# A change to a kernel

A Trainium2 kernel in raw Bass. Each change is traced through the code before it is run; then its result is given, and at the end why.

## The inputs

From the reference program:

~~~python
D_MODEL = 1024
BATCH = 1
SEQ = 1024
DEPTH = 1
DEC_BATCH = 8
DEC_SEQ = 1
PAST_LEN = 8192
PAGE_SIZE = 128
MIX_WIDTH = D_MODEL
SB_WIDTH = MIX_WIDTH // 2
SSM_WIDTH = MIX_WIDTH - SB_WIDTH
SB_HEAD_DIM = 64
SB_HEADS = SB_WIDTH // SB_HEAD_DIM
SB_BIAS_INIT = -8.0
SSM_GROUP = 16
SSM_GROUPS = SSM_WIDTH // SSM_GROUP
SSM_STATE = 64
D_FF = 2816
N_MEM = 256
X_HEADS = 4
X_HEAD_DIM = D_MODEL // X_HEADS
Q_BLOCK = 128
EPS = 1e-6
DT_MIN = 0.001
DT_MAX = 0.1
A_RE_CLIP = -1e-4
kernel_name = 'hymba_stickbreak_s5_macaron_step'
F32 = jnp.float32
~~~

The reference program's inputs, by name, type and shape:

~~~text
x_prompt: float32 [1, 1024, 1024]
x_sample: float32 [8, 1, 1024]
cache_k: float32 [1, 640, 128, 8, 64]
cache_v: float32 [1, 640, 128, 8, 64]
state_ssm_re: float32 [1, 8, 32, 64]
state_ssm_im: float32 [1, 8, 32, 64]
cache_mem_k: float32 [1, 8, 256, 4, 256]
cache_mem_v: float32 [1, 8, 256, 4, 256]
page_table: int32 [8, 64]
mem_prompt: float32 [1, 256, 1024]
g_ffn1: float32 [1, 1024]
w_ffn1_gate: float32 [1, 1024, 2816]
w_ffn1_up: float32 [1, 1024, 2816]
w_ffn1_down: float32 [1, 2816, 1024]
g_mix: float32 [1, 1024]
w_in: float32 [1, 1024, 2048]
sb_bias: float32 [1, 8]
ssm_a_re: float32 [1, 32, 64]
ssm_a_im: float32 [1, 32, 64]
ssm_log_dt: float32 [1, 32]
ssm_b_re: float32 [1, 32, 64, 16]
ssm_b_im: float32 [1, 32, 64, 16]
ssm_c_re: float32 [1, 32, 16, 64]
ssm_c_im: float32 [1, 32, 16, 64]
ssm_d: float32 [1, 512]
w_glu: float32 [1, 512, 512]
b_glu: float32 [1, 512]
g_sb_out: float32 [1, 512]
g_ssm_out: float32 [1, 512]
w_out: float32 [1, 1024, 1024]
g_xattn: float32 [1, 1024]
g_mem: float32 [1, 1024]
w_xq: float32 [1, 1024, 1024]
w_xk: float32 [1, 1024, 1024]
w_xv: float32 [1, 1024, 1024]
w_xo: float32 [1, 1024, 1024]
g_ffn2: float32 [1, 1024]
w_ffn2_gate: float32 [1, 1024, 2816]
w_ffn2_up: float32 [1, 1024, 2816]
w_ffn2_down: float32 [1, 2816, 1024]
g_final: float32 [1024]
~~~

## The kernel

This version passes the check below. Parts that the changes do not touch are left out, as marked.

~~~python
import math
from contextlib import ExitStack
import concourse.bass as bass
from concourse import mybir
from concourse.alu_op_type import AluOpType as ALU
F32 = mybir.dt.float32
F32R = mybir.dt.float32r
I32 = mybir.dt.int32
ACT = mybir.ActivationFunctionType
AX = mybir.AxisListType
ds = bass.ds
P = 128
# ... lines 13 to 16 left out
NT = NP + NS
# ... lines 18 to 26 left out
class Stream:
# ... lines 28 to 32 left out
        self.landed = list(k.landed_ahead[name]) if self.begun else []
# ... lines 34 to 40 left out
    def load(self, eng, n, c, src, shape=None):
# ... lines 42 to 53 left out
    def hi(self, act, n, c, turn, free=None, used=None):
# ... lines 55 to 59 left out
    def lo(self, dve, n, c):
        dve.wait_ge(self.hi_done, n + 1)
        dve.tensor_tensor(self.k.wlo[c % W_RING][:, 0:self.width], self.slots[self.slot(n, c)][:, 0:self.width],
                          self.k.whi[c % W_RING][:, 0:self.width].bitcast(F32), ALU.subtract).then_inc(self.lo_done, 1)
# ... lines 64 to 76 left out
def three_passes(pe, out, whi, wlo, rhi, rlo, first, last):
    pe.matmul(out, whi, rhi, start=first, stop=False)
    pe.matmul(out, whi, rlo, start=False, stop=False)
    return pe.matmul(out, wlo, rhi, start=False, stop=last)
class Late:
    def __init__(self, k, name, tiles, src, gain, hi, lo, square=None, acc=None, root=None, mean=None, banks=(), blocks=KD,
                 first=1):
        self.k, self.tiles, self.src, self.gain, self.blocks, self.first_sums = k, tiles, src, gain, blocks, first
        self.has_root = root is not None
        self.hi_, self.lo_, self.square_, self.acc, self.root, self.mean_, self.banks = hi, lo, square, acc, root, mean, banks
        self.hi_done, self.lo_done, self.squared, self.added, self.summed, self.averaged, self.rooted, self.inverse = (
            k.sem(f"{name}_{s}") for s in ("hi_done", "lo_done", "squared", "added", "summed", "averaged", "rooted", "inverse"))
    def at(self, m):
        t, k = divmod(m, self.blocks)
        return (t, k) + tuple(self.tiles[t])
    def count(self):
        return len(self.tiles) * self.blocks
    def hi(self, act, m):
        t, k, t0, n = self.at(m)
        act.activation(self.hi_[:, k, t0:t0 + n], self.src(k, t0, n), ACT.Copy, scale=self.gain(k)).then_inc(self.hi_done, 1)
    def lo(self, v, m):
        t, k, t0, n = self.at(m)
        v.wait_ge(self.hi_done, m + 1)
        v.scalar_tensor_tensor(out=self.lo_[:, k, t0:t0 + n], in0=self.src(k, t0, n), scalar=self.gain(k),
                               in1=self.hi_[:, k, t0:t0 + n].bitcast(F32), op0=ALU.mult, op1=ALU.subtract).then_inc(self.lo_done, 1)
    def operand(self, pe, t, k):
        pe.wait_ge(self.lo_done, t * self.blocks + k + 1)
    def squares(self, act, t):
        t0, n = self.tiles[t]
        act.activation(self.acc[:, t, 0:n], self.src(0, t0, n), ACT.Square).then_inc(self.squared, 1)
        ring = self.square_.shape[1]
        for k in range(1, self.blocks):
            j = t * (self.blocks - 1) + k - 1
            if j >= ring:
                act.wait_ge(self.added, j - ring + 1)
            act.activation(self.square_[:, j % ring, 0:n], self.src(k, t0, n), ACT.Square).then_inc(self.squared, 1)
    def adds(self, v, t):
        n = self.tiles[t][1]
        ring = self.square_.shape[1]
        for k in range(1, self.blocks):
            j = t * (self.blocks - 1) + k - 1
            v.wait_ge(self.squared, t * self.blocks + k + 1)
            if k > 1:
                v.wait_ge(self.added, j)
            v.tensor_tensor(self.acc[:, t, 0:n], self.acc[:, t, 0:n], self.square_[:, j % ring, 0:n], ALU.add).then_inc(self.added, 1)
    def sums(self, pe, t):
        n = self.tiles[t][1]
        pe.wait_ge(self.added, (t + 1) * (self.blocks - 1))
        if t >= len(self.banks):
            pe.wait_ge(self.averaged, t - len(self.banks) + 1)
        pe.matmul(self.k.ps[self.banks[t % len(self.banks)]][:, 0:n], self.k.ones[:, :], self.acc[:, t, 0:n],
                  start=True, stop=True).then_inc(self.summed, 1)
    def roots(self, act, t):
        t0, n = self.tiles[t]
        act.wait_ge(self.summed, t + 1)
# ... lines 132 to 136 left out
        t0, n = self.tiles[t]
# ... lines 138 to 146 left out
        t0, n = self.tiles[t]
        return self.root[:, t0:t0 + n]
class Final:
# ... lines 150 to 155 left out
        self.k, self.tiles, self.acc, self.square = k, tiles, acc, square
# ... lines 157 to 165 left out
    def square_of(self, act, m):
        t, k = divmod(m, KD)
        t0, n = self.tiles[t]
        j = m - t - 1
        if k and j >= 2:
            act.wait_ge(self.added, j - 1)
        act.activation(self.square[:, j % 2, 0:n] if k else self.acc[:, t, 0:n], self.k.xT[:, k, t0:t0 + n], ACT.Square).then_inc(self.squared, 1)
    def gain_of(self, act, m):
        t, k = divmod(m, KD)
        t0, n = self.tiles[t]
        act.activation(self.scaled[:, k, t0:t0 + n], self.k.xT[:, k, t0:t0 + n], ACT.Copy,
                       scale=self.k.gains[:, 5, k:k + 1]).then_inc(self.gained, 1)
    def add_of(self, v, m):
# ... lines 179 to 181 left out
        if k:
            v.wait_ge(self.squared, m + 1)
            if k > 1:
                v.wait_ge(self.added, j)
            v.tensor_tensor(self.acc[:, t, 0:n], self.acc[:, t, 0:n], self.square[:, j % 2, 0:n], ALU.add).then_inc(self.added, 1)
    def sums(self, pe, g):
        b, m, p = self.GROUPS[g]
        pe.wait_ge(self.added, self.TILES_BEFORE[g] * (KD - 1))
# ... lines 190 to 193 left out
        i.then_inc(self.summed, 1)
    def roots(self, act, g):
        b, m, p = self.GROUPS[g]
        act.wait_ge(self.summed, g + 1)
# ... lines 198 to 264 left out
class Project:
    def __init__(self, k, name, count, src, hi, lo, tiles, banks, blocks=KD, late=None, more=(), operand=None):
        self.k, self.count, self.src, self.hi_, self.lo_, self.late, self.operand = k, count, src, hi, lo, late, operand
        self.tiles, self.banks, self.blocks = tiles, banks, blocks
        self.w = Stream(k, name, blocks * P, more)
        self.summed = k.sem(f"{name}_summed")
# ... lines 271 to 284 left out
    def credits_drain(self, eng):
        eng.sem_inc(self.drained, len(self.banks))
    def act(self, act, drain=None, ahead=True, beside=None):
        T = len(self.tiles)
        def hi(n, c, turn):
            self.w.hi(act, n, c, turn, self.summed, n * T + T)
        def step(n, c, turn):
            self.half = turn - 1
            if drain:
                for t, (t0, size) in enumerate(self.tiles):
                    act.wait_ge(self.summed, n * T + (t + 1 + W_RING * T))
# ... lines 296 to 304 left out
        at = (0, 6, 12) if self.late.count() > 15 else (0, 3, 6)
        return at.index(m) if m in at else None
# ... lines 307 to 334 left out
    def dve(self, v, drain=None, ahead=True, beside=None):
        T = len(self.tiles)
        def step(n, c, turn):
            if drain:
                for t, (t0, size) in enumerate(self.tiles):
                    if self.late and self.late.has_root and n == 0:
                        self.late.invert(v, t)
                    v.wait_ge(self.summed, n * T + (t + 1 + W_RING * T))
# ... lines 343 to 350 left out
    def pe(self, pe, beside=None):
        T = len(self.tiles)
        pe.sem_inc(self.summed, W_RING * T)
        def step(n, c, turn):
            self.w.ready(pe, n)
            for t, (t0, size) in enumerate(self.tiles):
# ... lines 357 to 366 left out
                i.then_inc(self.summed, 1)
# ... lines 368 to 386 left out
        b, at = divmod(t, self.PERIOD)
# ... lines 388 to 396 left out
        b, at = divmod(t - self.VALUES - (self.PERIOD - 1), self.PERIOD)
# ... lines 398 to 406 left out
class Decode:
# ... lines 408 to 411 left out
    def __init__(self, k, name):
# ... lines 413 to 438 left out
        self.sums = k.sem(f"{name}_sums")
# ... lines 440 to 512 left out
    def later_pages(self, v, b):
        v.wait_ge(self.sums, b + 1)
# ... lines 515 to 522 left out
    def log_weights(self, v, b):
        v.wait_ge(self.within, b + 1)
        v.tensor_tensor(self.zb[:, :], self.zb[:, :], self.k.ps[7][:, :], ALU.subtract).then_inc(self.logw, 1)
        v.wait_ge(self.logw, b * 2 + 1)
        v.wait_ge(self.later, b * 9 + 9)
        v.tensor_tensor(self.zb[:, :], self.zb[:, :], self.later_sb[:, :], ALU.subtract).then_inc(self.logw, 1)
# ... lines 529 to 559 left out
    def page_sums(self, pe, b):
# ... lines 561 to 563 left out
        pe.matmul(self.k.ps[7][:, :], self.k.ones[:, :], self.e[:, :], start=True, stop=True).then_inc(self.sums, 1)
# ... lines 565 to 587 left out
class LastKeys:
# ... lines 589 to 596 left out
        at = lambda name, shape, kb: k.nc.alloc_sbuf_tensor_at(name, shape, F32, offset=k.x_offset + kb * 1024)
# ... lines 598 to 605 left out
    def load(self, pool, late):
        pool.wait_ge(self.tables_in, 32)
        pool.wait_ge(late.squared, late.count())
# ... lines 609 to 630 left out
class LastWeights:
    PAGES = 64
    def __init__(self, k, z, zb, e, later, tri, bias, w, bank):
        self.k, self.z, self.zb, self.e, self.later_sb, self.tri, self.bias, self.w, self.bank = k, z, zb, e, later, tri, bias, w, bank
        self.tables_in, self.consts, self.biased, self.kept, self.softplus_done, self.sums, self.later, self.within, self.logw, self.done = (
            k.sem(f"lastw_{s}") for s in ("tables_in", "consts", "biased", "kept", "softplus", "sums", "later", "within", "logw", "done"))
# ... lines 637 to 645 left out
    def dve(self, v):
# ... lines 647 to 657 left out
        v.wait_ge(self.sums, 1)
# ... lines 659 to 663 left out
        v.tensor_tensor(self.zb[:, :], self.zb[:, :], bank[:, :], ALU.subtract).then_inc(self.logw, 1)
        v.wait_ge(self.logw, 1)
        v.wait_ge(self.later, 9)
        v.tensor_tensor(self.zb[:, :], self.zb[:, :], self.later_sb[:, :], ALU.subtract).then_inc(self.logw, 1)
# ... lines 668 to 677 left out
    def page_sums(self, pe):
        pe.wait_ge(self.softplus_done, 1)
        pe.matmul(self.k.ps[self.bank], self.k.ones[:, :], self.e[:, :], start=True, stop=True).then_inc(self.sums, 1)
# ... lines 681 to 684 left out
class Values:
# ... lines 686 to 717 left out
    def load(self, eng, parity, pages):
        for n in pages[parity::2]:
            if n >= self.VR:
                eng.wait_ge(self.v_used, n // 4 - self.VR // 4 + 1)
            page = eng.value_load(self.pages[0:1, n:n + 1], min_val=0, max_val=639)
            eng.dma_start(self.vt[:, n % self.VR], self.values[:, ds(page, 1), :]).then_inc(self.v_in[n % self.VR], 16)
# ... lines 724 to 749 left out
class Kernel:
# ... lines 751 to 755 left out
    def sem(self, name):
        return self.nc.alloc_semaphore(name=name)
    def at(self, name, shape, dt=F32):
        size = 4
        for n in shape[1:]:
            size *= n
        t = self.nc.alloc_sbuf_tensor_at(name, shape, dt, offset=self.cursor)
        self.cursor += (size + 31) // 32 * 32
        return t
    def persistent(self):
# ... lines 766 to 769 left out
        self.raw = self.at("raw", [P, RAW_RING, D])
        self.whi = [self.at(f"whi{s}", [P, D], F32R) for s in range(W_RING)]
        self.wlo = [self.at(f"wlo{s}", [P, D], F32R) for s in range(W_RING)]
# ... lines 773 to 779 left out
        self.ps = [self.psum[:, b * 512:(b + 1) * 512] for b in range(8)]
# ... lines 781 to 805 left out
        self.landed_ahead = {stage: [self.sem(f"{stage}_ahead{n}") for n in range(RAW_RING)] for stage in self.first_units}
        self.ws_dram = [scratch(f"ws{b}_scratch", [P, 512]) for b in range(NS - Timetable.WEIGHED_HERE)]
        self.weights_kept = self.sem("weights_kept")
    def load_ahead(self, sp, stage, n):
        sp.dma_start(self.raw[:, n, :].rearrange("p (k m) -> p k m", k=KD), self.first_units[stage][n]).then_inc(self.landed_ahead[stage][n], 16)
    def samples_ahead(self):
        nc, a, o, ps, place = self.nc, self.a, self.o, self.ps, self.place
        CH, RING, NFF, FB = 256, 5, FF // 256, FF // P
# ... lines 814 to 836 left out
        proj = place("a_proj", [NS, 2048], 24, ring=True)
# ... lines 838 to 875 left out
        at = {item: n for n, item in enumerate(order)}
# ... lines 877 to 884 left out
        landed = [self.sem(f"a_landed{r}") for r in range(RING)]
# ... lines 886 to 889 left out
        with nc.Block() as block:
            @block.sync
            def _(sp):
                sp.dma_start(xs[:, :], a["x_sample"]).then_inc(q["x_in"], 16)
                for n in range(len(units)):
                    if n >= RING:
                        sp.wait_ge(q["used"], n - RING + 1)
                    sp.dma_start(wide_view(n), units[n]).then_inc(landed[n % RING], 16)
# ... lines 898 to 948 left out
            def _(act):
# ... lines 950 to 954 left out
                def sample_root(j, src, ready, value):
                    act.wait_ge(q[ready], value)
                    act.activation(sq[:, :].rearrange("p (k m) -> p k m", k=KD), src, ACT.Square).then_inc(q["squared"], 1)
                    act.wait_ge(q["sums"], j + 1)
# ... lines 959 to 1018 left out
                def hi(m):
# ... lines 1020 to 1045 left out
            def _(v):
# ... lines 1047 to 1211 left out
                def normed(t):
                    part = slice(t * 512, (t + 1) * 512)
                    v.wait_ge(q["p_spread"], t + 1)
                    for k in range(KD + 1):
# ... lines 1216 to 1221 left out
                        if k:
# ... lines 1223 to 1225 left out
                            v.tensor_tensor(self.hlo[:, k - 1, part], scaled[:, (m - 1) % 2], self.hhi[:, k - 1, part].bitcast(F32),
                                            ALU.subtract).then_inc(q["p_lo"], 1)
# ... lines 1228 to 1235 left out
            def _(pe):
# ... lines 1237 to 1242 left out
                def sums(j):
                    pe.wait_ge(q["squared"], j + 1)
                    for k in range(KD):
                        i = mm(SUMS, self.ones[:, :], sq[:, k * NS:(k + 1) * NS], start=k == 0, stop=k == KD - 1)
                    i.then_inc(q["sums"], 1)
# ... lines 1248 to 1277 left out
                for c in range(NFF):
                    if c >= 2:
                        pe.wait_ge(q["acc_sb"], c - 1)
                    for j in range(2):
                        n = 2 * c + j
                        pe.wait_ge(landed[n % RING], 16 * (n // RING + 1))
# ... lines 1284 to 1310 left out
                for n in range(NFF):
                    pe.wait_ge(landed[(DOWN0 + n) % RING], 16 * ((DOWN0 + n) // RING + 1))
# ... lines 1313 to 1346 left out
                for c in range(8):
# ... lines 1348 to 1350 left out
                    pe.wait_ge(landed[n % RING], 16 * (n // RING + 1))
# ... lines 1352 to 1358 left out
    def ffn1(self):
        nc, a, ps = self.nc, self.a, self.ps
        self.cursor = self.arena
        name, tiles, gate, up, down = "ffn", PROMPT_TILES, a["w_ffn1_gate"], a["w_ffn1_up"], a["w_ffn1_down"]
        T, N, GROUPS, DOWNS, DR = 2, NP, FF // 256, 2 * KD, 2
# ... lines 1364 to 1366 left out
        ghi = self.at(f"{name}_ghi", [P, 2, N], F32R)
# ... lines 1368 to 1371 left out
        DOWN = (4, 5, 2, 3, 0, 1, 4, 5, 2, 3, 0, 1, 2, 3, 4, 5)
# ... lines 1373 to 1405 left out
        with nc.Block() as block:
# ... lines 1407 to 1436 left out
            def _(act):
                act.sem_inc(silu, T)
                w.hi(act, 0, 0, 1)
                w.hi(act, 1, 1, 1)
                def hi(n):
# ... lines 1442 to 1446 left out
                def g_hi_tile(i, f, t):
                    act.wait_ge(g_done, i * (2 * T) + (f * T + t + 1 + T))
                    act.wait_ge(down_ps, i * DOWNS + 1)
                    act.activation(ghi[:, f, t * 512:(t + 1) * 512], gt[:, t], ACT.Copy).then_inc(g_hi, 1)
# ... lines 1451 to 1459 left out
                for t in ticks:
# ... lines 1461 to 1465 left out
                    for n in split_in(t):
                        hi(n)
# ... lines 1468 to 1476 left out
            def _(v):
                w.credits_dve(v)
                v.sem_inc(g_done, T)
                v.sem_inc(g_lo, T)
                w.lo(v, 0, 0)
                w.lo(v, 1, 1)
# ... lines 1483 to 1487 left out
                def g_lo_tile(i, f, t):
                    v.wait_ge(g_hi, i * (2 * T) + (f * T + t + 1))
                    part = slice(t * 512, (t + 1) * 512)
                    v.tensor_tensor(glo[:, f, part], gt[:, t], ghi[:, f, part].bitcast(F32), ALU.subtract).then_inc(g_lo, 1)
# ... lines 1492 to 1500 left out
                def drain(i, m):
# ... lines 1502 to 1504 left out
                    v.scalar_tensor_tensor(out=x, in0=ps[DOWN[m]], scalar=0.5, in1=x, op0=ALU.mult,
                                           op1=ALU.add).then_inc(drained, 1)
                for t in ticks:
# ... lines 1508 to 1525 left out
                    for n in split_in(t):
                        w.lo(v, n, n % 6)
# ... lines 1528 to 1542 left out
            def _(pe):
                pe.sem_inc(down_ps, 1)
                def unit_tile(kind, i, f, t):
# ... lines 1546 to 1555 left out
                    for k in range(KD):
                        last = three_passes(pe, ps[bank], self.whi[n % 3][:, k * P:(k + 1) * P],
                                            self.wlo[n % 3][:, k * P:(k + 1) * P], hhi[:, k, t * 512:(t + 1) * 512],
                                            hlo[:, k, t * 512:(t + 1) * 512], k == 0, k == KD - 1)
                    last.then_inc(up_ps if is_up else gate_ps, 1)
                def down_tile(i, m):
# ... lines 1562 to 1568 left out
                    before = [x for x in range(m) if DOWN[x] == DOWN[m]]
                    if before:
                        pe.wait_ge(drained, i * DOWNS + before[-1] + 1)
                    elif DOWN[m] in GATE:
                        units_of_gate = min(2 * i + 3, 2 * GROUPS)
                        pe.wait_ge(silu, units_of_gate * T + DOWN[m] - GATE[0] + 1)
                    elif DOWN[m] in UP:
                        pe.wait_ge(g_done, i * (2 * T) + (T + DOWN[m] - UP[0] + 1 + T))
                    elif i:
                        pe.wait_ge(drained, (i - 1) * DOWNS + last_down(DOWN[m]) + 1)
                    for f in range(2):
                        j = three_passes(pe, ps[DOWN[m]], self.whi[(n0 + f) % 3][:, k * P:(k + 1) * P],
                                         self.wlo[(n0 + f) % 3][:, k * P:(k + 1) * P], ghi[:, f, t * 512:(t + 1) * 512],
# ... lines 1582 to 1605 left out
                for t in range(plan.TICKS, plan.TICKS + plan.PERIOD):
                    beside(t)
    def seven_operands(self, name):
        H, KH = NT // 2, KD // 2
        block = KH * H * 4 / 1024
        where = {"b11": (4, 5), "t2": (6, 7), "t3": (0, 1), "t4": (2, 12), "b21": (3, 8), "t1": (9, 13), "b22": (10, 11)}
# ... lines 1612 to 1631 stand in the diff
                    if j >= 3:
                        eng.wait_ge(added, j - 2)
                    eng.activation(square[:, j % 3, 0:size] if n else acc[:, t, 0:size], x[:, n, t0:t0 + size], ACT.Square).then_inc(squared, 1)
                k = n % KH
                if n < KH:
                    eng.activation(hi[B11][:, k], x[:, k, 0:H], ACT.Copy, scale=g(k)).then_inc(b11_hi, 1)
                    eng.activation(b12[:, k], x[:, k, H:NT], ACT.Copy, scale=g(k)).then_inc(b12_in, 1)
                else:
                    eng.wait_ge(t2_sum, k + 1)
                    eng.activation(hi[T2][:, k], total[T2][:, k], ACT.Copy).then_inc(t2_hi, 1)
            return beside
# ... lines 1643 to 1648 stand in the diff
                                           op1=ALU.add).then_inc(t2_sum, 1)
                    v.scalar_tensor_tensor(out=total[T3][:, k], in0=x[:, n, H:NT], scalar=g(n), in1=b12[:, k], op0=ALU.mult,
                                           op1=ALU.subtract).then_inc(t3_sum, 1)
                    v.wait_ge(t2_sum, k + 1)
                    v.scalar_tensor_tensor(out=total[T4][:, k], in0=x[:, n, 0:H], scalar=g(n), in1=total[T2][:, k], op0=ALU.mult,
                                           op1=ALU.subtract).then_inc(t4_sum, 1)
                    v.wait_ge(t2_hi, k + 1)
                    v.wait_ge(t4_sum, k + 1)
                    v.tensor_tensor(lo[T2][:, k], total[T2][:, k], hi[T2][:, k].bitcast(F32), ALU.subtract).then_inc(t2_lo, 1)
                for t, (t0, size) in enumerate(tiles):
                    j = 3 * (n - 1) + t
                    if n:
                        v.wait_ge(squared, 3 * n + t + 1)
                        if n > 1:
                            v.wait_ge(added, j - 2)
                        v.tensor_tensor(acc[:, t, 0:size], acc[:, t, 0:size], square[:, j % 3, 0:size], ALU.add).then_inc(added, 1)
                if n < KH:
                    v.wait_ge(b11_hi, k + 1)
                    v.scalar_tensor_tensor(out=lo[B11][:, k], in0=x[:, k, 0:H], scalar=g(k), in1=hi[B11][:, k].bitcast(F32), op0=ALU.mult,
                                           op1=ALU.subtract).then_inc(b11_lo, 1)
                    v.wait_ge(b12_in, k + 1)
                    v.scalar_tensor_tensor(out=total[T1][:, k], in0=x[:, k, 0:H], scalar=g(k), in1=b12[:, k], op0=ALU.mult,
                                           op1=ALU.subtract).then_inc(t1_sum, 1)
            return beside
        return act, dve
    def ffn_by_seven(self, name, gate, up, down, gain):
        a, ps = self.a, self.ps
        tiles = ALL_TILES
        T, N = len(tiles), NT
        GROUPS = FF // 256
        TILES_DOWN = KD * T
# ... lines 1680 to 1686 stand in the diff
        glo = self.at(f"{name}_glo", [P, 2, N], F32R)
        ghi_f = self.place(f"{name}_g_temp", [P, 2, N], arena_off)
        glo_f = self.place(f"{name}_g", [P, 2, N], arena_off + 8.0625)
        mean = self.place(f"{name}_mean", [P, T, 344], arena_off + 4.03125)
        root = self.at(f"{name}_root", [P, N])
# ... lines 1692 to 1698 stand in the diff
        final = Final(self, tiles, y_acc, y_square)
        landed = self.landed_ahead["ffn2"]
        b_hi, b_lo, raw_free, s_sum, w_hi, w_lo, product_ps, u_copied, combined, silu, g_hi, g_lo, \
            down_ps, added = (self.sem(f"{name}_{s}") for s in (
                "b_hi", "b_lo", "raw_free", "s_sum", "w_hi", "w_lo", "product_ps", "u_copied",
                "combined", "silu", "g_hi", "g_lo", "down_ps", "added"))
        DOWN = 3 * [6, 7, 2, 3, 4, 5] + 3 * [6, 7]
        X, Y, Z = (self.psum[:, b * 512:(b + 2) * 512].rearrange("p (a n) -> p a n", a=2)[:, :, 0:S] for b in (0, 2, 4))
        SLOT = [[X, Y, Z, Y, X, Z, Y], [X, Z, Y, Z, X, Y, Z]]
        cols = lambda x, half: x[:, half * H:(half + 1) * H].rearrange("p (a n) -> p a n", a=2)
# ... lines 1709 to 1715 stand in the diff
        SUM_FOR = [None, 3, 2, None, None, 1, 4]
        SUMS, FS = 8, ((1, 0), (0, 0), (1, 1), (0, 1))
        def gate_unit(wt, i, f):
            return wt.rearrange("(k p) n -> p k n", p=P)[:, :, ds(i * 256 + f * P, P)]
        def down_unit(i, f):
            return down.rearrange("(b p) n -> p b n", p=P)[:, ds(i * 2 + f, 1), :]
        def groups(eng, body):
            body(0, False)
            with eng.Fori(1, GROUPS - 1) as i:
# ... lines 1725 to 1729 left out
        with self.nc.Block() as block:
            @block.sync
            def _(sp):
                def pair(i, turn, unit, parts):
                    sp.wait_ge(raw_free, i * 3 + turn)
                    for f in range(2):
                        sp.dma_start(self.raw[:, f, :].rearrange("p (k m) -> p k m", k=parts), unit(f)).then_inc(landed[f], 16)
# ... lines 1737 to 1744 left out
            def _(act):
                def split(i, ph, o):
                    if SUM_FOR[o]:
                        act.wait_ge(s_sum, i * SUMS + 4 * ph + SUM_FOR[o])
                    else:
                        for r in range(2):
                            act.wait_ge(landed[r], i * 48 + 16 * ph + 16)
                    if ph == 0 and o in (2, 3, 4, 5):
                        if not is_first(i):
                            act.wait_ge(down_ps, i * TILES_DOWN)
                    elif ph == 0 and o in (0, 1):
                        if not is_first(i):
                            act.wait_ge(product_ps, i * OPS - (1 if o == 0 else 0))
                    else:
                        act.wait_ge(product_ps, i * OPS + (7 * ph + o - 5))
                    act.activation(half_slot(self.whi, 7 * ph + o), SOURCE[o], ACT.Copy).then_inc(w_hi, 1)
                def split_down(i, f):
# ... lines 1762 to 1768 stand in the diff
                    elif not is_first(i):
                        act.wait_ge(combined, i * COMBOS - (COMBOS - 17))
                    act.wait_ge(product_ps, i * OPS + 7 * ph + 1)
                    act.activation(u1[:, :, :], X, ACT.Copy).then_inc(u_copied, 1)
                def silu_of(i, n):
                    f, half = FS[n]
                    act.wait_ge(combined, i * COMBOS + (4, 6, 9, 11)[n])
                    act.activation(quarter(glo_f, f, half), quarter(glo_f, f, half), ACT.Silu).then_inc(silu, 1)
                def hi_of(i, n):
                    f, half = FS[n]
                    act.wait_ge(combined, i * COMBOS + (16, 19, 23, 26)[n])
                    act.activation(quarter(ghi, f, half), quarter(glo_f, f, half), ACT.Copy).then_inc(g_hi, 1)
                def mean_of(t):
                    n = tiles[t][1]
                    act.wait_ge(late.summed, t + 1)
                    act.activation(mean[:, t, 0:n], ps[(6, 7, 6)[t]][:, 0:n], ACT.Copy, scale=1.0 / D, bias=EPS).then_inc(late.averaged, 1)
# ... lines 1785 to 1792 stand in the diff
                mean_of(0)
                split(0, 0, 3)
                act.wait_ge(b_lo, KH)
                copy_first(0, 0)
                operand(B21, lambda k: x[:, KH + k, 0:H], lambda k: g(KH + k))
                split(0, 0, 4)
# ... lines 1799 to 1803 left out
                operand(T1, lambda k: total[T1][:, k])
                split(0, 0, 5)
                split(0, 0, 6)
                operand(B22, lambda k: x[:, KH + k, H:N], lambda k: g(KH + k))
                def body(i, last):
                    if not is_first(i):
                        for o in (2, 3, 4, 5):
                            split(i, 0, o)
                        copy_first(i, 0)
                        split(i, 0, 6)
                    split(i, 1, 0)
                    split(i, 1, 1)
                    silu_of(i, 0)
                    split(i, 1, 2)
                    silu_of(i, 1)
                    split(i, 1, 3)
                    silu_of(i, 2)
                    split(i, 1, 4)
                    split(i, 1, 5)
                    silu_of(i, 3)
                    copy_first(i, 1)
                    split(i, 1, 6)
# ... lines 1826 to 1831 left out
                    if not last:
                        split(i + 1, 0, 0)
                        split(i + 1, 0, 1)
                    else:
                        for m in range(TILES_DOWN):
                            act.wait_ge(added, i * TILES_DOWN + (m + 1))
# ... lines 1838 to 1841 left out
            @block.vector
            def _(v):
                def low(i, ph, o):
                    n = 7 * ph + o
                    v.wait_ge(w_hi, i * LOS + (n + 1))
                    ins = v.tensor_tensor(half_slot(self.wlo, n), SOURCE[o], half_slot(self.whi, n).bitcast(F32), ALU.subtract)
# ... lines 1848 to 1854 stand in the diff
                def sum1(i, ph):
                    for r in range(2):
                        v.wait_ge(landed[r], i * 48 + 16 * ph + 16)
                    v.tensor_tensor(s1[:, :], a21, a22, ALU.add).then_inc(s_sum, 1)
                def sum3(i, ph):
                    v.tensor_tensor(a21, a11, a21, ALU.subtract).then_inc(s_sum, 1)
                def sum2(i, ph):
                    v.wait_ge(s_sum, i * SUMS + 4 * ph + 1)
                    v.tensor_tensor(a11, s1[:, :], a11, ALU.subtract).then_inc(s_sum, 1)
                def sum4(i, ph):
                    v.wait_ge(s_sum, i * SUMS + 4 * ph + 3)
                    v.tensor_tensor(a12, a12, a11, ALU.subtract).then_inc(s_sum, 1)
                def begin(i, ph):
                    sum1(i, ph)
                    low(i, ph, 0)
                    sum3(i, ph)
                    sum2(i, ph)
                    low(i, ph, 1)
# ... lines 1873 to 1900 left out
                def c22(i, ph, base):
                    t = ghi_f if ph else glo_f
                    part(i, ph, 5)
                    combine(i, base, u2[:, :, :], u2[:, :, :], SLOT[ph][5], ALU.subtract)
                    combine(i, base + 1, quarter(t, 1, 1), u3[:, :, :], SLOT[ph][5], ALU.subtract)
# ... lines 1906 to 1911 left out
                def lo_of(i, n):
                    f, half = FS[n]
                    v.wait_ge(g_hi, i * 4 + n + 1)
                    v.tensor_tensor(quarter(glo, f, half), quarter(glo_f, f, half), quarter(ghi, f, half).bitcast(F32), ALU.subtract).then_inc(g_lo, 1)
                def drain(i, m):
                    t, k = divmod(m, KD)
                    t0, n = tiles[t]
                    y = x[:, k, t0:t0 + n]
# ... lines 1920 to 1927 stand in the diff
                    for k in range(KH):
# ... lines 1929 to 1941 stand in the diff
                second(0, 0, 1)
                scaled_lo(B21, 2, 0)
                low(0, 0, 4)
                third(0, 0, 2)
                operand_lo(T1, 3)
                low(0, 0, 5)
                sum4(0, 0)
                low(0, 0, 6)
# ... lines 1950 to 1953 left out
                def body(i, last):
                    if not is_first(i):
                        for o in (2, 3, 4, 5):
                            low(i, 0, o)
                        sum4(i, 0)
                        low(i, 0, 6)
# ... lines 1960 to 1965 left out
                    low(i, 1, 2)
                    c22(i, 0, 7)
                    low(i, 1, 3)
                    c12(i, 0, 10)
                    low(i, 1, 4)
                    low(i, 1, 5)
                    sum4(i, 1)
                    low(i, 1, 6)
# ... lines 1974 to 1997 left out
            def _(pe):
                def product(i, ph, j, free=None, count=0):
                    n = 7 * ph + j
                    start = is_first(i) and ph == 0
                    pe.wait_ge(w_lo, i * LOS + (n + 1))
                    if free is not None:
                        pe.wait_ge(free, count)
                    out, whi, wlo = SLOT[ph][j], half_slot(self.whi, n), half_slot(self.wlo, n)
                    for k in range(KH):
                        if start and j > 1:
                            pe.wait_ge(b_lo, KH * (j - 2) + k + 1)
                        for q in range(2):
                            last = three_passes(pe, out[:, q], whi[:, k * P:(k + 1) * P], wlo[:, k * P:(k + 1) * P],
                                                bhi[j][:, k, q * S:(q + 1) * S], blo[j][:, k, q * S:(q + 1) * S],
                                                k == 0, k == KH - 1)
                    last.then_inc(product_ps, 1)
                def square_sums(t):
# ... lines 2015 to 2017 left out
                    pe.matmul(ps[(6, 7, 6)[t]][:, 0:n], self.ones[:, :], acc[:, t, 0:n], start=True, stop=True).then_inc(late.summed, 1)
                def body(i, last):
# ... lines 2020 to 2025 left out
                    product(i, 0, 1, *(() if first else (added, i * TILES_DOWN - (TILES_DOWN - 18))))
# ... lines 2027 to 2040 left out
                    pe.wait_ge(w_lo, i * LOS + 16)
                    for m in range(TILES_DOWN):
# ... lines 2043 to 2046 left out
                        earlier = [y for y in range(m) if DOWN[y] == DOWN[m]]
                        if earlier:
                            pe.wait_ge(added, i * TILES_DOWN + (earlier[-1] + 1))
                        elif DOWN[m] in (2, 3):
                            pe.wait_ge(combined, i * COMBOS + 21)
                        elif DOWN[m] in (4, 5):
                            pe.wait_ge(combined, i * COMBOS + 24)
                        elif first:
                            pe.wait_ge(late.averaged, T)
# ... lines 2056 to 2063 stand in the diff
                final.pe(pe)
    def project_in(self):
        nc, a = self.nc, self.a
        self.cursor = self.arena
        self.qkvu = self.at("qkvu", [P, 16, NP])
        self.after_qkvu = self.cursor
        hhi = self.at("in_hhi", [P, KD, NP], F32R)
        hlo = self.at("in_hlo", [P, KD, NP], F32R)
        self.cursor = self.after_qkvu - 4 * 4096
        square, acc, mean = (self.at(f"in_{n}", [P, 2, 512]) for n in ("square", "acc", "mean"))
        root = self.place("in_root", [P, NP], 128)
        late = Late(self, "in_n", PROMPT_TILES, lambda k, t0, n: self.xT[:, k, t0:t0 + n],
                    lambda k: self.gains[:, 1, k:k + 1], hhi, hlo, square, acc, root, mean, [6, 7])
        proj = Project(self, "in", 16, lambda n, c, half: a["w_in"].rearrange("(k p) n -> p k n", p=P)[:, :, ds(n * P, P)],
                       hhi, hlo, PROMPT_TILES, [0, 1, 2, 3, 4, 5], late=late)
# ... lines 2079 to 2108 left out
        nc, a, o, ps = self.nc, self.a, self.o, self.ps
# ... lines 2110 to 2127 left out
        S = {n: self.sem(f"at_{n}") for n in names}
# ... lines 2129 to 2302 left out
    def ssm(self):
        nc, a, o, ps = self.nc, self.a, self.o, self.ps
        T, L, C, G = 16, 8, 16, 32
        XW, SW = P + 40, P + 1
        place = self.place
# ... lines 2308 to 2323 left out
        S = [place("s_S0", [P, T, SW], 33), place("s_S1", [P, T, SW], 21, ring=True)]
        yg = place("s_yg", [P, L, 512], 0)
        gT = place("s_gT", [P, 4, NT], 16)
        ghi = place("s_ghi", [P, 4, NT], 33, F32R)
# ... lines 2328 to 2341 left out
        glu = Project(self, "glu", 4, lambda n, c, half: a["w_glu"].rearrange("(k p) n -> p k n", p=P)[:, :, n * P:(n + 1) * P],
                      ghi, glo, ALL_TILES, [0, 1, 2, 3, 4, 5], blocks=4, operand=lambda pe, t: pe.wait_ge(q["split_lo"], t + 1))
# ... lines 2344 to 2351 left out
        with nc.Block() as block:
# ... lines 2353 to 2400 left out
            def _(act):
# ... lines 2402 to 2445 left out
                for t_, (t0, n) in enumerate(ALL_TILES):
                    act.activation(ghi[:, :, t0:t0 + n], gT[:, :, t0:t0 + n], ACT.Copy).then_inc(q["split_hi"], 1)
# ... lines 2448 to 2457 left out
            def _(v):
# ... lines 2459 to 2520 left out
                for t_, (t0, n) in enumerate(ALL_TILES):
                    v.wait_ge(q["split_hi"], t_ + 1)
                    v.tensor_tensor(glo[:, :, t0:t0 + n], gT[:, :, t0:t0 + n], ghi[:, :, t0:t0 + n].bitcast(F32),
                                    ALU.subtract).then_inc(q["split_lo"], 1)
# ... lines 2525 to 2622 left out
    def place(self, name, shape, kb, dt=F32, ring=False):
        off = (self.ring_start if ring else self.arena) + int(kb * 1024) // 32 * 32
        size = 4
        for n in shape[1:]:
            size *= n
        assert off + size <= (self.ring_end if ring else self.nc.sbuf_usable_end), name
        return self.nc.alloc_sbuf_tensor_at(name, shape, dt, offset=off)
    def memory(self):
        nc, a, o, ps = self.nc, self.a, self.o, self.ps
        NM = 256
        place = self.place
# ... lines 2634 to 2653 left out
        proj = Project(self, "m", 16, lambda n, c, half: view(("w_xk", "w_xv")[c % 2])[:, :, ds(half * P, P)],
                       hhi, hlo, [(0, NM)], [0, 1, 2], late=late, more=[place(f"m_raw{i}", [P, D], 64 + 0 * i)[:, :] for i in range(0)] + [place(f"m_raw{i}", [P, D], at)[:, :] for i, at in enumerate((121, 86.5))])
# ... lines 2656 to 2732 left out
    def add_product(self, name, weight, hi, lo, next_stage, late=None, after=None, ahead=None):
        nc, a = self.nc, self.a
        proj = Project(self, name, KD, lambda n, c, half: a[weight].rearrange("(k p) n -> p k n", p=P)[:, :, ds(n * P, P)],
                       hi, lo, ALL_TILES, [0, 1, 2, 3, 4, 5], late=late)
# ... lines 2737 to 2758 left out
    def mix(self):
        place = self.place
        hi = place("mix_hi", [P, KD, NT], 0, F32R)
        lo = place("mix_lo", [P, KD, NT], 81, F32R)
        late = Late(self, "mix_n", ALL_TILES, lambda k, t0, n: (self.oT, self.ossm)[k // 4][:, k % 4, t0:t0 + n],
                    lambda k: self.gains[:, 6, k:k + 1], hi, lo)
        self.add_product("mix", "w_out", hi, lo, "xq", late, lambda sp: sp.wait_ge(self.memory_stored, 32))
    def cross_queries(self):
        nc, a, place = self.nc, self.a, self.place
# ... lines 2768 to 2771 left out
        acc = place("x_acc", [P, 3, 344], 133.75)
# ... lines 2773 to 2776 left out
        proj = Project(self, "xq", KD, lambda n, c, half: a["w_xq"].rearrange("(k p) n -> p k n", p=P)[:, :, ds(n * P, P)],
                       self.xhi, self.xlo, ALL_TILES, [0, 1, 2, 3, 4, 5], late=late)
# ... lines 2779 to 2796 left out
    def cross(self):
        nc, a, ps, place = self.nc, self.a, self.ps, self.place
# ... lines 2799 to 2804 left out
        sums = place("c_sums", [P, 2, 4], 44.8)
# ... lines 2806 to 2824 left out
        with nc.Block() as block:
# ... lines 2826 to 2912 left out
            def _(v):
                v.tensor_reduce(sel[:, :], self.ident[:, :].rearrange("p (h b) -> p b h", b=NS), AX.X, ALU.add).then_inc(q["kept"], 1)
                for i in range(GR + 2):
                    if i < GR:
# ... lines 2917 to 2926 left out
                        v.reciprocal(sums[:, i % 2], sums[:, i % 2]).then_inc(q["inverse"], 1)
# ... lines 2928 to 2945 left out
                    if i >= 2:
                        h, half = divmod(i - 2, 2)
                        for d in range(2):
                            v.wait_ge(q["o_hi"], 2 * (i - 2) + d + 1)
                            v.tensor_tensor(self.xlo[:, 2 * h + d, half * 512:(half + 1) * 512], ps[6 + d],
                                            self.xhi[:, 2 * h + d, half * 512:(half + 1) * 512].bitcast(F32), ALU.subtract).then_inc(q["o_lo"], 1)
# ... lines 2952 to 2954 left out
                v.tensor_tensor(self.xlo[:, :, NP:NT], ps[4][:, 0:KD * NS].rearrange("p (k m) -> p k m", k=KD),
                                self.xhi[:, :, NP:NT].bitcast(F32), ALU.subtract).then_inc(q["o_lo"], 1)
# ... lines 2957 to 3062 left out
~~~

## The check

Each version is built for the chip and then run in the instruction-level simulator with its race detector on. The run must end, and the outputs must be finite and agree with the reference within bounds. A version can fail by a data race, a semaphore race, a deadlock, NaN or inf, wrong values, a read of memory that it has not written, or a refusal by the build. The simulator fills memory that was never written with NaN and refuses most reads of bytes that still belong to an earlier tile.

## Change 1, to the kernel above

~~~diff
--- before.py
+++ after.py
@@ -1612,20 +1612,31 @@
         hi = [self.place(f"{name}_{x}_hi", [P, KH, H], block * h, F32R) for x, (h, _) in where.items()]
         lo = [self.place(f"{name}_{x}_lo", [P, KH, H], block * l, F32R) for x, (_, l) in where.items()]
         sums = {x: self.place(f"{name}_{x}", [P, KH, H], block * (16 if x == "t3" else l)) for x, (_, l) in where.items()}
-        return hi, lo, [sums[x] for x in where], self.place(f"{name}_acc", [P, 3, 344], 14 * block)
+        s1 = self.place(f"{name}_s1", [P, KH * P], 142416 / 1024)
+        return hi, lo, [sums[x] for x in where], self.place(f"{name}_acc", [P, 3, 344], 14 * block), s1
     def seven_ahead(self, proj, gain):
         tiles = ALL_TILES
         H, KH = NT // 2, KD // 2
         B11, T2, T3, T4, _, T1, _ = range(7)
-        hi, lo, total, acc = self.seven = self.seven_operands("ffn2")
+        hi, lo, total, acc, s1 = self.seven = self.seven_operands("ffn2")
         b12 = self.place("xo_next_b12", [P, KH, H], 15 * KH * H * 4 / 1024)
         square = self.place("xo_next_square", [P, 3, 344], 14 * KH * H * 4 / 1024 + 4.03125)
-        b11_hi, b11_lo, b12_in, t1_sum, t2_sum, t2_hi, t2_lo, t3_sum, t4_sum, squared, added = (self.sem(f"xo_next_{n}") for n in (
-            "b11_hi", "b11_lo", "b12_in", "t1_sum", "t2_sum", "t2_hi", "t2_lo", "t3_sum", "t4_sum", "squared", "added"))
+        b11_hi, b11_lo, b12_in, t1_sum, t2_sum, t2_hi, t2_lo, t3_sum, t4_sum, squared, added, w_hi, w_lo, s_sum = (self.sem(f"xo_next_{n}") for n in (
+            "b11_hi", "b11_lo", "b12_in", "t1_sum", "t2_sum", "t2_hi", "t2_lo", "t3_sum", "t4_sum", "squared", "added", "w_hi", "w_lo", "s_sum"))
+        landed = self.landed_ahead["ffn2"]
+        a11, a21, a22 = self.raw[:, 0, 0:512], self.raw[:, 1, 0:512], self.raw[:, 1, 512:1024]
+        whi, wlo = ([t[2][:, h * 512:(h + 1) * 512] for h in range(2)] for t in (self.whi, self.wlo))
         x = self.xT
         g = lambda k: self.gains[:, gain, k:k + 1]
         def act(eng):
             def beside(n):
+                if n == 6:
+                    eng.wait_ge(landed[0], 16)
+                    eng.wait_ge(proj.summed, 3 * 8 + 3)
+                    eng.activation(whi[0], a11, ACT.Copy).then_inc(w_hi, 1)
+                if n == 7:
+                    eng.wait_ge(s_sum, 3)
+                    eng.activation(whi[1], a11, ACT.Copy).then_inc(w_hi, 1)
                 for t, (t0, size) in enumerate(tiles):
                     eng.wait_ge(proj.drained, len(proj.banks) + 3 * n + t + 1)
                     j = 3 * (n - 1) + t
@@ -1643,6 +1654,18 @@
         def dve(v):
             def beside(n):
                 k = n % KH
+                if n == 6:
+                    v.wait_ge(landed[0], 16)
+                    v.wait_ge(landed[1], 16)
+                    v.tensor_tensor(s1[:, :], a21, a22, ALU.add).then_inc(s_sum, 1)
+                    v.wait_ge(w_hi, 1)
+                    v.tensor_tensor(wlo[0], a11, whi[0].bitcast(F32), ALU.subtract).then_inc(w_lo, 1)
+                    v.tensor_tensor(a21, a11, a21, ALU.subtract).then_inc(s_sum, 1)
+                    v.wait_ge(s_sum, 1)
+                    v.tensor_tensor(a11, s1[:, :], a11, ALU.subtract).then_inc(s_sum, 1)
+                if n == 7:
+                    v.wait_ge(w_hi, 2)
+                    v.tensor_tensor(wlo[1], a11, whi[1].bitcast(F32), ALU.subtract).then_inc(w_lo, 1)
                 if n >= KH:
                     v.wait_ge(proj.drained, len(proj.banks) + 3 * n + 3)
                     v.scalar_tensor_tensor(out=total[T2][:, k], in0=x[:, n, H:NT], scalar=g(n), in1=total[T1][:, k], op0=ALU.mult,
@@ -1680,7 +1703,7 @@
         H, S, KH = NT // 2, NT // 4, KD // 2
         OPS, LOS, COMBOS = 14, 16, 26
         B11, T2, T3, T4, B21, T1, B22 = range(7)
-        bhi, blo, total, acc = self.seven
+        bhi, blo, total, acc, s1 = self.seven
         arena_off = 14 * KH * H * 4 / 1024
         self.cursor = self.arena + 14 * KH * H * 4
         ghi = self.at(f"{name}_ghi", [P, 2, N], F32R)
@@ -1692,7 +1715,6 @@
         u1 = self.at(f"{name}_u1", [P, 2, S])
         u2 = self.at(f"{name}_u2", [P, 2, S])
         u3 = self.at(f"{name}_u3", [P, 2, S])
-        s1 = self.at(f"{name}_s1", [P, KH * P])
         y_acc = self.place(f"{name}_y_acc", [P, T, 344], 70)
         y_square = self.place(f"{name}_y_square", [P, 2, 344], 75)
         late = Late(self, f"{name}_n", tiles, None, None, None, None, None, acc, root, mean, [6, 7])
@@ -1709,7 +1731,7 @@
         quarter = lambda t, f, half: cols(t[:, f], half)
         rms = lambda half: cols(root, half)
         def half_slot(t, n):
-            return t[n % 6 // 2][:, n % 2 * 512:n % 2 * 512 + 512]
+            return t[(n + 4) % 6 // 2][:, n % 2 * 512:n % 2 * 512 + 512]
         raw = [self.raw[:, r] for r in range(2)]
         a11, a12, a21, a22 = raw[0][:, 0:512], raw[0][:, 512:1024], raw[1][:, 0:512], raw[1][:, 512:1024]
         SOURCE = [a11, a11, a21, a22, a12, s1[:, :], a12]
@@ -1762,7 +1784,7 @@
                     for r in range(2):
                         act.wait_ge(landed[r], i * 48 + 48)
                     act.wait_ge(product_ps, i * OPS + (10, 12)[f])
-                    act.activation(self.whi[1 + f][:, :], raw[f], ACT.Copy).then_inc(w_hi, 1)
+                    act.activation(self.whi[f][:, :], raw[f], ACT.Copy).then_inc(w_hi, 1)
                 def copy_first(i, ph):
                     if ph:
                         act.wait_ge(combined, i * COMBOS + 5)
@@ -1785,8 +1807,7 @@
                 def operand(b, src, scale=lambda k: 1.0):
                     for k in range(KH):
                         act.activation(bhi[b][:, k], src(k), ACT.Copy, scale=scale(k)).then_inc(b_hi, 1)
-                split(0, 0, 0)
-                split(0, 0, 1)
+                act.sem_inc(w_hi, 2)
                 operand(T3, lambda k: total[T3][:, k])
                 split(0, 0, 2)
                 operand(T4, lambda k: total[T4][:, k])
@@ -1848,7 +1869,7 @@
                     ins.then_inc(w_lo, 1)
                 def low_down(i, f):
                     v.wait_ge(w_hi, i * LOS + 15 + f)
-                    v.tensor_tensor(self.wlo[1 + f][:, :], raw[f], self.whi[1 + f][:, :].bitcast(F32), ALU.subtract).then_inc(w_lo, 1)
+                    v.tensor_tensor(self.wlo[f][:, :], raw[f], self.whi[f][:, :].bitcast(F32), ALU.subtract).then_inc(w_lo, 1)
                 def free_raw(i, n):
                     v.wait_ge(w_lo, i * LOS + n)
                     v.sem_inc(raw_free, 1)
@@ -1920,8 +1941,8 @@
                     v.wait_ge(down_ps, i * TILES_DOWN + (m + 1))
                     v.scalar_tensor_tensor(out=y, in0=ps[DOWN[m]][:, 0:n], scalar=0.5, in1=y, op0=ALU.mult,
                                            op1=ALU.add).then_inc(added, 1)
-                def operand_lo(b, j, blocks=range(KH)):
-                    for k in blocks:
+                def operand_lo(b, j):
+                    for k in range(KH):
                         v.wait_ge(b_hi, KH * j + k + 1)
                         v.tensor_tensor(blo[b][:, k], total[b][:, k], bhi[b][:, k].bitcast(F32), ALU.subtract).then_inc(b_lo, 1)
                 def scaled_lo(b, j, c0):
@@ -1929,13 +1950,9 @@
                         v.wait_ge(b_hi, KH * j + k + 1)
                         v.scalar_tensor_tensor(out=blo[b][:, k], in0=x[:, KH + k, c0:c0 + H], scalar=g(KH + k), in1=bhi[b][:, k].bitcast(F32),
                                                op0=ALU.mult, op1=ALU.subtract).then_inc(b_lo, 1)
-                sum1(0, 0)
-                low(0, 0, 0)
-                sum3(0, 0)
-                sum2(0, 0)
-                operand_lo(T3, 0, range(2))
-                low(0, 0, 1)
-                operand_lo(T3, 0, range(2, KH))
+                v.sem_inc(w_lo, 2)
+                v.sem_inc(s_sum, 3)
+                operand_lo(T3, 0)
                 low(0, 0, 2)
                 operand_lo(T4, 1)
                 low(0, 0, 3)
@@ -2056,8 +2073,8 @@
                         else:
                             pe.wait_ge(added, i * TILES_DOWN)
                         for f in range(2):
-                            ins = three_passes(pe, ps[DOWN[m]][:, 0:n], self.whi[1 + f][:, k * P:(k + 1) * P],
-                                               self.wlo[1 + f][:, k * P:(k + 1) * P], ghi[:, f, t0:t0 + n],
+                            ins = three_passes(pe, ps[DOWN[m]][:, 0:n], self.whi[f][:, k * P:(k + 1) * P],
+                                               self.wlo[f][:, k * P:(k + 1) * P], ghi[:, f, t0:t0 + n],
                                                glo[:, f, t0:t0 + n], f == 0, f == 1)
                         ins.then_inc(down_ps, 1)
                 groups(pe, body)
~~~

### Trace

1. The hunks in order.
 - `seven_operands`: s1 moves to `place(..., 142416 / 1024)` and joins the return value.
 - `seven_ahead`: semaphores w_hi, w_lo and s_sum are added, with views of raw[0], raw[1], whi[2] and wlo[2]. ACT `beside(6)` and `beside(7)` each gain a split.
 - DVE `beside`: three sums and two lows are added.
 - `ffn_by_seven`: s1 is unpacked and its `self.at` line is dropped.
 - `half_slot` shifts by 4.
 - `split_down`, `low_down` and the PE down pass use whi[f]/wlo[f].
 - ACT start: two splits become `act.sem_inc(w_hi, 2)`.
 - DVE start: the sums and lows become `sem_inc(w_lo, 2)` and `sem_inc(s_sum, 3)`. `operand_lo` loses `blocks`.

2. Does the slot rotation still close? Half slots number 6 and the new index is (n+4)%6. n=0,1 fall in whi[2], n=2,3 in whi[0], n=4,5 in whi[1], n=6,7 in whi[2], n=8,9 in whi[0], n=10,11 in whi[1], n=12,13 in whi[2]. Down f=0,1 take whi[0], whi[1], after n=8,9 and n=10,11. `product_ps` at `(10, 12)[f]` covers exactly those. The next group's n=0,1 reuse whi[2] after n=12,13, covered by `i * OPS - (1 if o == 0 else 0)`. Splits o=2..5 of the next group follow `down_ps`. The rotation is consistent.

3. Is whi[2] free while the earlier projection still runs? Its units use c % 3. Taking c as the unit number for the eight units, whi[2] holds units 2 and 5. `summed` starts at W_RING*T = 9 and gains 3 per unit, so unit 5 ends at 9+18 = 27. The new wait is `proj.summed, 3 * 8 + 3` = 27. The DVE writes wlo[2] after `w_hi` 1, which follows that wait. Units 6 and 7 use slots 0 and 1. This closes.

4. Are the sums in the earlier stage ordered? sum1 waits for both landed semaphores and writes s1. ACT reads a11 into whi[0] of the new pair, and the DVE waits `w_hi` 1 before its low and before overwriting a11. sum3 follows, then `s_sum` 1, then sum2 writes a11. ACT at n=7 waits `s_sum` 3, which needs all three sums; the DVE then waits `w_hi` 2. The raw bytes come from `load_ahead`. The sync lines that issue it are left out, so whether both loads can land before DVE `beside(6)` is not settled by printed code.

5. Do the counters match in the FFN? ACT adds 2 to w_hi, the DVE adds 2 to w_lo and 3 to s_sum. The removed lines made 2 splits, 2 lows and 3 sums. LOS=16 and SUMS=8 still hold. `product(0,0,0)` waits w_lo 1 and finds 2. The data were written in the earlier stage, before this block. The removed `landed` waits were met there, and later ones use 16*ph+16, unchanged.

6. Where does s1 lie? With NT = 1032, H=516, S=258, KH=4, one block is 4*516*4 = 8256 bytes. In the earlier stage b12 is block 15 (123840 to 132096) and t3 is block 16 (132096 to 140352), both below s1. acc and square end at 123840. None of these printed buffers meets s1.

7. Where does s1 lie against the FFN's own cursor buffers? The cursor starts at 14*8256 = 115584. ghi is 2*1032*4 = 8256, ending at 123840. glo ends at 132096. root is 4128, ending at 136224. Each of u1, u2, u3 is 2*258*4 = 2064 bytes, which `at` rounds by `(size + 31) // 32 * 32` to 2080. So u1 starts at 136224, u2 at 138304 and u3 at 140384; the data of u3 end at 142448 and the cursor then stands at 142464. The old s1 started at 142464.

8. The new s1: `int(kb * 1024) // 32 * 32` of 142416 is 4450*32 = 142400. It runs to 144448. The constant 142416 equals 136224 + 3*2064, the sum without the rounding. So bytes 142400 to 142448 belong to both u3 and s1: the last 12 floats of u3's second half are the first 12 floats of s1. `place` checks only the upper end, so the build does not object on the printed line.

9. Are u3 and s1 live together? `begin(i, ph)` starts with `sum1`, which writes s1 for phase 1. In `body`, `low(i, 1, 2)` is followed by `c22(i, 0, 7)`, which reads `u3` of phase 0 in `combine(i, base + 1, quarter(t, 1, 1), u3...)`. `low(i, 1, 2)` needs phase 1's sum3, so sum1 of phase 1 is already done. After c22 comes `low(i, 1, 5)`, whose SOURCE[5] is s1, and ACT's `split(i, 1, 5)` reads it too. So at c22 both u3 of phase 0 and s1 of phase 1 are needed.

10. The line that writes u3 for phase 0 is left out, but either place harms. If it precedes sum1(i,1), c22 reads 12 columns of weight sums per partition in place of a product combination. If it follows, s1's first 12 columns of weights hold activations when split 5 and low 5 read them. Both sets of bytes are finite and written, so no NaN follows.

11. Does it show first as a race? The writers of u3 and s1 named in printed lines are DVE instructions, in one queue. sum2 waits `s_sum` after sum1, ordering later DVE reads. ACT reaches `split(i, 1, 5)` after `silu_of(i, 2)`, which waits combined 9, past the uses of u3 at base 7 and 8. The DVE's low 5 then waits on w_hi. These waits, meant for other buffers, order most of the crossing accesses. An unsynchronised write after write between the hidden u3 combine and sum1 stays possible; the Trainium skill says the VectorE queue is strict FIFO, yet warns that same-engine reads after writes are unsafe without a wait.

12. Weighing: the rotation, counters and free waits hold. The 48-byte overlap of s1 with u3 spoils values in every group and both schedules of the hidden write. A race report on the same bytes is the second possibility, and a stall from the unseen load order a distant third. The forecast is finite wrong values.

Verdict before the run: it gives wrong values (chance of passing: 6 in 100).

### Result

The version failed with a data race.

~~~text
RaceCondition: Single-core race (core 0)
READ(ffn2_s1_32318) without proper synchronization with prior op WRITE(ffn2_u3_33284) which is DVE instruction #1907, but this READ is only synchronized with DVE instructions through #1895.
Prior Instruction I-33914 : DVE TensorTensor wait:S[ffn2_combined]>=1 out=[dt.float32@ffn2_u3_33284_set:[[516, 128], [1, 516]]] in=[dt.float32@ffn2_u2_33283_set:[[516, 128], [1, 516]], dt.float32@banks_set+2048:[[4096, 128], [512, 2], [1, 258]]] op=AluOpType.add  update:S[ffn2_combined]++1
Current Instruction I-33435 : ACT Activation wait:S[ffn2_s_sum]>=1 out=[dt.float32r@whi1_52_set+512:[[1024, 128], [1, 512]]] in=[dt.float32@ffn2_s1_32318_set:[[512, 128], [1, 512]], 0, 1, 0] func=ActivationFunctionType.Copy  update:S[ffn2_w_hi]++1
~~~

## Trying a fix

Step 8 found it: 142416 sums the `u` buffers without `at`'s rounding. The message's `u3` write likely is `third(0, 0, 2)` (offset 2048 is bank 4, `Z`); its read is `split(0, 0, 5)` of `s1`, into `whi1` at 512. Start `s1` at 142464, the cursor after `u3`.

~~~diff
--- before.py
+++ after.py
@@ -1613,5 +1613,5 @@
         lo = [self.place(f"{name}_{x}_lo", [P, KH, H], block * l, F32R) for x, (_, l) in where.items()]
         sums = {x: self.place(f"{name}_{x}", [P, KH, H], block * (16 if x == "t3" else l)) for x, (_, l) in where.items()}
-        s1 = self.place(f"{name}_s1", [P, KH * P], 142416 / 1024)
+        s1 = self.place(f"{name}_s1", [P, KH * P], 142464 / 1024)
         return hi, lo, [sums[x] for x in where], self.place(f"{name}_acc", [P, 3, 344], 14 * block), s1
     def seven_ahead(self, proj, gain):
~~~

142464 is 4452 times 32, so `place` keeps it, and `u3` data end at 142448. The bytes 142464 to 144512 are those the old `s1` held in this stage, so the end still fits. The risk is the earlier stage: a left-out buffer could start between 144448 and 144512, or the left-out load order could hide a second fault. The rotation and counters recount correctly, so a pass is likely. Chance of passing: 90 in 100.

The patched version passed the check.

The pass confirms that ending the 48-byte overlap removes the reported race; the patched version was not run on a chip. It cures the fault, adds no wait and gives up no part of the change. That the write is `third(0, 0, 2)` stays likely, since its definition is left out. The forecast's fears of a left-out buffer behind `s1` and of a load-order fault did not show in the check.

## Why change 1 failed

The rule is the message's: a read must be synchronised with an earlier write of the same bytes. Before the change `self.at` placed s1 behind u3's padding, so the two needed no order between them. A chip would be harmed, since by the code two live buffers share bytes. If `third` is that write, even an early ACT read leaves `low(0, 0, 5)` subtracting from spoiled s1.

The trace in hindsight. Steps 7 and 8 found the cause with correct numbers. Step 11 went wrong: it looked only at phase 1 and found that waits "order most of the crossing accesses", so the race became a second possibility behind wrong values. It also counted a use of `u3` at base 7, where the printed `c22` uses only `u2`; the read of `u3` is at `base + 1`, which is 8. The prologue was never walked for this overlap.

The printed DVE prologue has `third(0, 0, 2)` before `low(0, 0, 5)`, while ACT runs `operand(T1, ...)` and then `split(0, 0, 5)`. That split's wait on the sums is already met by the 3 that step 5 counted, though step 5 did not check that wait. Nothing in `split` ties the first group's read to a u3 combine. An overlap used by two engines under waits meant for other buffers should have put the race ahead of wrong values.

Step 9's phase 1 conflict remains plausible, but the failing run stopped at the race and did not test it. The load order doubted in step 4 is untouched in the patched version, which passed.

To carry over. When a buffer moves from a cursor allocator to a hand-computed offset, add up the neighbours with the allocator's rounding. If bytes overlap, list every engine's accesses to both buffers, the prologue included, before choosing between a race, a refused read and wrong values.
